# A change to a kernel

A Trainium2 kernel in Tile. Each change is traced through the code before it is run; then its result is given, and at the end why.

## The inputs

From the reference program:

~~~python
D_MODEL = 1024
BATCH = 1
SEQ = 512
DEPTH = 1
HEAD_DIM = 64
RWKV_WIDTH = D_MODEL // 2
RWKV_HEADS = RWKV_WIDTH // HEAD_DIM
DECAY_LORA = 64
ICLR_LORA = 64
RWKV_GN_EPS = 64e-5
NSA_WIDTH = D_MODEL // 4
NSA_HEADS = NSA_WIDTH // HEAD_DIM
N_BRANCH = 3
CMP_BLOCK = 32
CMP_STRIDE = 16
SEL_BLOCK = 64
SEL_TOPK = 16
WINDOW = 512
MEM_LEN = 256
MEM_WIDTH = D_MODEL // 4
MEM_HEADS = 4
MEM_HEAD_DIM = MEM_WIDTH // MEM_HEADS
MIX_WIDTH = RWKV_WIDTH + NSA_WIDTH + MEM_WIDTH
ROPE_THETA = 500000.0
ROPE_DIM = HEAD_DIM // 4
Q_BLOCK = 128
NORM_EPS = 1e-6
NEG_INF = -1e30
FORCE_SCORE = 1e4
RWKV_SIZES = (RWKV_WIDTH, RWKV_WIDTH, RWKV_WIDTH, RWKV_WIDTH, DECAY_LORA, ICLR_LORA)
NSA_SIZES = (NSA_WIDTH, NSA_WIDTH, NSA_HEADS * N_BRANCH) + (HEAD_DIM,) * 6
MEM_SIZES = (MEM_WIDTH, MEM_WIDTH)
RWKV_COLS = sum(RWKV_SIZES)
NSA_COLS = sum(NSA_SIZES)
MEM_COLS = sum(MEM_SIZES)
IN_COLS = RWKV_COLS + NSA_COLS + MEM_COLS
DEPTH_2 = 2
CHUNK = 64
QBLOCK = 128
EPS = 1e-6
SB_DH = 64
def setup_inputs(seed=0):
    out = dict(first_inputs(seed))
    for name, value in second_inputs(seed + 1).items():
        if name != "x":
            out[name + "_2"] = value
    return out
def setup_inputs(seed=0):
    import zlib
    import numpy as np
    out = dict(_drawn_inputs(seed))
    spreads = {}
    factors = {'rwkv_w_up': 8.0,
     'rwkv_k_k': 3.803,
     'rwkv_ln_w': 3.191,
     'rwkv_ln_b': 6.769,
     'nsa_gate_b': 4.463,
     'nsa_out_g': 2.962,
     'mem_out_g': 2.835,
     'ev_norm_2': 3.02,
     'diff_lq1_2': 8.0,
     'diff_subln_2': 5.265,
     'mla_g_cq_2': 8.0,
     'mla_g_ckv_2': 8.0,
     'od_norm_2': 6.231,
     'xa_norm_2': 8.0,
     'xa_mem_norm_2': 8.0,
     'final_norm_2': 2.845}
    for name, (base, spread) in spreads.items():
        noise = np.random.default_rng([zlib.crc32(name.encode()), seed]).standard_normal(out[name].shape)
        drawn = base * np.exp(spread * noise) if base else spread * noise
        out[name] = jnp.asarray(drawn.astype(out[name].dtype))
    for name, factor in factors.items():
        out[name] = (out[name] * factor).astype(out[name].dtype)
    return out
~~~

## The kernel

This version passes the check below. Parts that the changes do not touch are left out, as marked.

~~~python
import math
from collections import namedtuple
from contextlib import ExitStack, contextmanager
import numpy as np
import concourse.bass as bass
import concourse.tile as tile
from concourse import mybir
F32 = mybir.dt.float32
F32R = mybir.dt.float32r
BF16 = mybir.dt.bfloat16
AF = mybir.ActivationFunctionType
ALU = mybir.AluOpType
AX = mybir.AxisListType
P = 128
T = 512
# ... lines 16 to 19 left out
NCH = T // CH
MASKED = -float(2.0 ** 100)
EPS = 1e-6
# ... lines 23 to 28 stand in the diff
        "nsa_cmp_k_w2", "nsa_cmp_v_w1", "nsa_cmp_v_w2", "nsa_gate_b", "nsa_out_g", "mem_norm_g",
        "w_mem_kv", "mem_out_g", "w_out", "norm_final_g", "mem_2", "ev_norm_2", "ev_w_in_2",
        "diff_lq1_2", "diff_lk1_2", "diff_lq2_2", "diff_lk2_2", "diff_subln_2", "mla_g_cq_2",
        "mla_w_uq_2", "mla_g_ckv_2", "mla_w_ukv_2", "ev_w_out_2", "od_norm_2", "sb_w_in_2",
        "sb_w_out_2", "xa_norm_2", "xa_mem_norm_2", "xa_wq_2", "xa_wkv_2", "xa_wo_2", "mlp_norm_2",
        "mlp_w1_2", "mlp_w2_2", "final_norm_2"]
_VECS = [("rwkv_mu", 17), ("rwkv_w0", 4), ("rwkv_a0", 4), ("rwkv_k_k", 4), ("rwkv_k_a", 4),
# ... lines 36 to 38 left out
         ("xa_norm_2", 16), ("xa_mem_norm_2", 16), ("mlp_norm_2", 16), ("final_norm_2", 8)]
def _tables():
# ... lines 41 to 49 left out
    out["seg"] = np.broadcast_to((np.arange(T) % CH != 0), (P, T)).astype(np.float32)
# ... lines 51 to 53 left out
    u = np.arange(T)[None, :] - 3 * P
    out["dist"] = np.where((np.arange(T)[None, :] - 3 * P) // CH <= p // CH, -np.abs(p - u) * 8.0,
                           MASKED).astype(np.float32)
    blk = 16 * np.arange(32)[None, None, :] + 31
    tt = (np.arange(NT)[None, :, None] * P + np.arange(P)[:, None, None])
    ok = (blk <= tt) & (np.arange(32)[None, None, :] < 31)
    out["cmpmask"] = ok.reshape(P, NT * 32).astype(np.float32)
    def rope(theta, h):
        inv = (np.float32(theta) ** (-np.arange(h, dtype=np.float32) / np.float32(h))).astype(np.float32)
        ang = (np.arange(T, dtype=np.float32)[:, None] * inv[None, :]).astype(np.float32).astype(np.float64)
# ... lines 64 to 66 left out
    out["ropem"] = rope(10000.0, 32)
    return out
def tile_kernel(ctx, tc, a, cst, cols, out, dbg=None):
# ... lines 70 to 76 stand in the diff
    const = ctx.enter_context(tc.tile_pool(name="const", bufs=1))
# ... lines 78 to 87 stand in the diff
        return banks.tile([P, 512], F32, name="psc", tag="psc")
    def ps_f():
        return banks.tile([P, 512], F32, name="psf", tag="psf")
# ... lines 91 to 94 left out
    def ps_x():
        return of(ps_r, ps_c, ps_f)
    def ps_any():
        return of(ps_r, ps_c, ps_f, acc_ps)
    def paged(pool, tag, n):
        return lambda name, dt=F32: pool.tile([P, T], dt, name=name, tag=tag, bufs=n)
    px = paged(pages, "px", 8)
    def pair(name, dt=F32):
        t_ = pages.tile([P, 2, T], dt, name=name, tag="py", bufs=10)
        return t_[:, 0], t_[:, 1]
    role = {}
    def page(kind):
        def new(name, dt=F32):
# ... lines 108 to 115 stand in the diff
        return pair(name, F32R)
    @contextmanager
    def space(name, side, *kinds, wides=0, mem=0):
        with tc.tile_pool(name=name, bufs=1, side=side, reuse_waits="tile") as pool:
            for *ks, n in kinds:
                for k in ks:
                    role[k] = paged(pool, ks[0], n)
            if wides:
                role["wide"] = lambda name: pool.tile([P, 1024], F32, name=name, tag="wide", bufs=wides)
            if mem:
                role["mem"] = lambda name: pool.tile([P, 256], F32, name=name, bufs=1)
            yield
# ... lines 128 to 134 stand in the diff
    K = {}
    def load_const(n, new=pf):
        off, w = cols[n]
        K[n] = new("k_" + n)[:, :w] if w > P else small.tile([P, w], F32, name="k_" + n, bufs=1)
# ... lines 139 to 141 left out
    vec = const.tile([P, nvec], F32, name="vec")
    nc.scalar.dma_start(out=vec, in_=a["vecs"])
    off, w = cols["ident"]
    ident = const.tile([P, P], F32, name="ident")
# ... lines 146 to 152 left out
    ones = const.tile([P, 1], F32, name="ones")
    V.memset(ones, 1.0)
    lam = const.tile([P, 1], F32, name="lam")
# ... lines 156 to 166 stand in the diff
            V.tensor_tensor(out=lo, in0=src, in1=hi.bitcast(F32), op=ALU.subtract)
        else:
            S.activation(hi, src, AF.Copy, scale=scale)
            V.scalar_tensor_tensor(out=lo, in0=src, scalar=scale, in1=hi.bitcast(F32), op0=ALU.mult,
                                   op1=ALU.subtract)
    def wsplit(shape, loads):
        raw = wpool.tile(shape, F32, name="wraw", tag="wraw", bufs=2)
        for sel, src in loads:
            nc.sync.dma_start(out=sel(raw), in_=src)
        hi = wpool.tile(shape, F32R, name="whi", tag="whi", bufs=2)
        lo = wpool.tile(shape, F32R, name="wlo", tag="wlo", bufs=2)
        split(raw, hi, lo)
        return hi, lo
    def wunit(W, k0, nk, c0, w):
        rows = lambda k, n, c, w_: W[k * P:(k + n) * P, c:c + w_].rearrange("(k p) c -> p k c", p=P)
        if isinstance(c0, tuple):
            wh = w // len(c0)
            return wsplit([P, nk, w], [(lambda r, i=i: r[:, :, i * wh:(i + 1) * wh], rows(k0, nk, c, wh))
                                       for i, c in enumerate(c0)])
        return wsplit([P, nk, w], [(lambda r: r, rows(k0, nk, c0, w))])
    def proj_T(W, c0, w, X, evac, N=T, k0=0, bank=acc_ps, pre=()):
        nk = len(X)
# ... lines 189 to 193 left out
        for c, cw in parts:
            nm = cw // P
            accs = [bank() for _ in range(nm)]
            for u in range(0, nk, 4):
                hi, lo = pre[u // 4] if pre else wunit(W, k0 + u, 4, c, cw)
                for m in range(nm):
                    for k in range(4):
                        xh, xl = X[u + k]
# ... lines 202 to 210 left out
    def proj_N(W, c0, w, X, evac, ntok=NT, k0=0, bank=acc_ps):
        nk = len(X)
        for c in range(0, w, 256):
            cw = min(256, w - c)
            units = [wunit(W, k0 + u, 4, c0 + c, cw) for u in range(0, nk, 4)]
            for t in range(ntok):
                acc = bank()
                ts_ = slice(t * P, (t + 1) * P)
                for kk in range(nk):
                    hi, lo = units[kk // 4]
                    xh, xl = X[kk]
# ... lines 222 to 226 left out
    def proj_wide(W, c0, w, X, evac):
        nk = len(X)
        accs = [bank() for bank in (acc_ps, ps_f) for _ in range(2)]
        for u in range(0, nk, 2):
            hi, lo = wunit(W, u, 2, c0, w)
            for t in range(NT):
                ts_ = slice(t * P, (t + 1) * P)
                for k in range(2):
                    xh, xl = X[u + k]
# ... lines 236 to 242 left out
        V.tensor_scalar(dst, src, scale, eps, op0=ALU.mult, op1=ALU.add)
        return G.tensor_tensor(out=dst, in0=dst, in1=mhalf[:, :dst.shape[1]], op=ALU.pow)
    xT = []
    class Norm:
        def __init__(self, gname=None, g0=0, engines=(G,)):
# ... lines 248 to 251 left out
        def square(self, ss, j, x_, engines=None, scale=1.0):
# ... lines 253 to 257 left out
            else:
                sq = psq("sq")
# ... lines 260 to 277 left out
        def broadcast(self, rn):
# ... lines 279 to 281 left out
            rb = prb("rb")
# ... lines 283 to 312 left out
    class Last(Norm):
        def part(self, j):
            V.tensor_scalar(xT[j], xT[j], vcol("final_norm_2", j), None, op0=ALU.mult)
        def finish(self):
            _, rb = super().finish()
# ... lines 318 to 320 left out
    def out_proj(W, X, nm):
        def evac(j, ps):
            V.tensor_tensor(out=xT[j], in0=xT[j], in1=ps, op=ALU.add)
            nm.add(j)
        yield from proj_T(W, 0, D, X, evac, bank=ps_any)
    def softmax_map(ps, E, sm, scale=1.0):
        nm = small.tile([P, 1], F32, name="nm", tag="nm")
        V.tensor_reduce(nm, ps, axis=AX.X, op=ALU.max, negate=True)
        if not isinstance(scale, float) or scale != 1.0:
            V.tensor_scalar(nm, nm, scale, None, op0=ALU.mult)
        S.activation(E, ps, AF.Exp, bias=nm, scale=scale, accum_out=sm)
    def column(name):
        return small.tile([P, 1], F32, name=name, tag=name, bufs=6)
    def times_v(ps, E, n, v, w, eng=None):
# ... lines 335 to 341 left out
    def heads_rs(sq_of, n, dv, eps, new=psq):
        ss = small.tile([P, n], F32, name="nh_ss", tag="nh_ss" + new.__name__)
        sq = new("nh_sq")
# ... lines 345 to 353 left out
    def to_feature(srcs, dst, scale=None, bank=ps_x):
# ... lines 355 to 358 left out
    def stack_q(src, dst, scale=None):
# ... lines 360 to 367 left out
    def stack_v(src, dst, n, scale):
        d4 = dst[:, :n * P].rearrange("p (h s d) -> p h s d", s=2, d=64)
        s3 = src.rearrange("p (h d) -> p h d", d=64)
        S.activation(d4[:, :, 0], s3, AF.Copy, scale=scale)
        V.scalar_tensor_tensor(out=d4[:, :, 1], in0=s3, scalar=scale, in1=d4[:, :, 0].bitcast(F32), op0=ALU.mult,
                               op1=ALU.subtract)
    def whole_v(dst, po, hs, os_):
        S.copy(dst[hs], po[os_])
        V.tensor_tensor(out=dst[hs], in0=po[hs], in1=dst[hs], op=ALU.add)
    def stacked_qk(ps, q, k, lo, t, n, start=True, stop=False):
# ... lines 378 to 380 left out
    held = []
    def hold(job):
        held.append(job)
# ... lines 384 to 386 left out
    def load_x(each=lambda j: None):
        for j in range(KD):
            t_ = px("xT")
# ... lines 390 to 404 stand in the diff
                hm.append((hp[0][:, cs], hp[1][:, cs]))
            if known:
                pass
            elif q == 0:
                S.activation(ss, t_, AF.Square)
            else:
                S.activation(t_, t_, AF.Square)
                G.tensor_tensor(out=ss, in0=ss, in1=t_, op=ALU.add)
            yield
        if known:
            return
        pt = bank()
        for t in range(2):
            for i in range(2):
                PE.matmul(pt[:, t:t + 1], ss[:, 256 * i + t * P:256 * i + (t + 1) * P], ones, start=(i == 0),
                          stop=(i == 1))
        rn = res["rn"] = small.tile([P, 2], F32, name="mrn_" + name, bufs=1)
        rsqrt(rn, pt[:, :2], 1.0 / D, EPS)
# ... lines 423 to 429 stand in the diff
        V.tensor_copy(identb, ident)
        for n in ("causal", "strict", "chunk"):
# ... lines 432 to 436 left out
        for i in (1, 2):
            lql = pe("lam")
            lq, lk = lql[:, :64], lql[:, 64:128]
            for t_, n in ((lq, f"diff_lq{i}_2"), (lk, f"diff_lk{i}_2")):
                src = a[n]
                nc.sync.dma_start(out=t_, in_=bass.AP(tensor=src.tensor, offset=src.offset, ap=[[0, P], [1, 64]]))
# ... lines 443 to 446 left out
            e.append(e_)
        V.tensor_tensor(out=lam, in0=e[0], in1=e[1], op=ALU.subtract)
        V.tensor_scalar(lam, lam, lam_init, None, op0=ALU.add)
    def first_block():
        Y = [None] * KD
        mp, np_, late = {}, {}, []
        with space("first", "left", ("pf", "e", "o", NF - 1), ("vs", 4)), space("yb", "right", ("yb", 4)):
            with space("proj", "right", ("h", 16), ("rb", 1)):
                with space("pu", "left", ("u", 2), wides=1):
                    with space("feat", "left", ("ft", "ss", "sq", 6), ("ft1", 6), ("c", 3)):
                        W, nrm, pre = a["w_in"][0], [], []
                        nm = Norm("norm_in_g", 0, (G, V))
                        def start(j):
                            nm.part(j)
                            if j % 4 == 0:
                                pre.append(wunit(W, j, 4, 2048, 128))
                        load_x(start)
                        h = nm.h
                        def norms():
                            for j in range(KD):
                                nm.square(nm.ss, j, xT[j])
                            nrm.extend(nm.finish())
                        lora = pcs("lora")
                        run(shifted(h, nrm, W, 2048, 128, [lora], [16], norms, pre, ps_f))
                        xT.clear()
                        S.activation(lora[0:64], lora[0:64], AF.Tanh)
                        R = rwkv(h, nrm, W, lora, Y)
                        run(R.pairs())
# ... lines 475 to 481 stand in the diff
                run(R.chunks())
                run(nsa_proj(h, nrm, W, np_))
                run(memory_q(h, nrm, W, mp))
            with space("att", "right", ("nk", 4), ("e", 4), ("et", 4), ("mo", 6)):
                ng = nsa(np_, late)
# ... lines 487 to 492 stand in the diff
        second_pages()
        nm = Twice("norm_final_g", "ev_norm_2")
        run(out_proj(a["w_out"][0], Y, nm))
        return nm
    def by_row(dst, rb):
        def evac(m, ps):
            V.tensor_tensor(out=dst[m], in0=ps, in1=rb[:, :ps.shape[1]], op=ALU.mult)
        return evac
    def by_token(dst, rn, eng="a"):
        def evac(t, c, w, ps):
            if eng == "a":
                S.activation(dst(t, c, w), ps, AF.Copy, scale=rn[:, t:t + 1])
            else:
                V.tensor_scalar(dst(t, c, w), ps, rn[:, t:t + 1], None, op0=ALU.mult)
        return evac
    def shifted(h, nrm, W, c0, w, dst, mus, before=None, pre=(), bank=acc_ps):
        def evac(m, ps):
            if before:
                before()
            raw = px("raw")
            V.tensor_tensor(out=raw, in0=ps, in1=nrm[1], op=ALU.mult)
            df = px("df")
            G.tensor_tensor(out=df[:, 1:], in0=raw[:, :T - 1], in1=raw[:, 1:], op=ALU.subtract)
            S.mul(df[:, 0:1], raw[:, 0:1], -1.0)
            V.scalar_tensor_tensor(out=dst[m], in0=df, scalar=vcol("rwkv_mu", mus[m]), in1=raw, op0=ALU.mult,
                                   op1=ALU.add)
        yield from proj_T(W, c0, w, h, evac, bank=bank, pre=pre)
    Rwkv = namedtuple("Rwkv", "pairs inverse gates chunks")
    def rwkv(h, nrm, W, lora, Y):
# ... lines 522 to 550 left out
        KB, AR, vs, bo, pc, gt = [], [], [], [], [], []
        def pairs():
# ... lines 553 to 558 left out
            def features(j):
                rT, kT, vT = rkv[j]
                bank, new = ((ps_r, pft), (ps_c, pft1))[j % 2]
# ... lines 562 to 586 left out
                sq = new("ksq")
# ... lines 588 to 598 left out
                kb, ar = (pages.tile([P, NCH, 2, CH], F32, name=n, tag="py", bufs=10) for n in ("kb", "ar"))
# ... lines 600 to 619 left out
                V.tensor_tensor(out=r_, in0=c3(rT), in1=c3(Pb), op=ALU.mult)
                pbn = bank()
# ... lines 622 to 625 left out
                for l_, x_ in ((KB, kb), (AR, ar), (vs, vT), (bo, bon), (pc, pcj)):
                    l_.append(x_)
            run(project(0))
            for j in range(4):
                if j < 3:
                    run(project(j + 1))
                yield from features(j)
        def gates():
            gt.extend(px("gT") for _ in range(4))
# ... lines 635 to 640 stand in the diff
        wk = {}
        def inverse():
            Ld = wide("Ld").rearrange("p (i j) -> p i j", j=32)
# ... lines 644 to 663 left out
            for j in range(4):
                bs = slice(8 * j, 8 * j + 8)
                yb = pyb("Yb").rearrange("p (b x i) -> p b x i", x=2, i=32)
                V.tensor_tensor(out=yb, in0=Ys[:, :, bs].rearrange("p i b -> p b i")[:, :, None].to_broadcast(
# ... lines 668 to 670 left out
                Lx = page("lx")("Lx")[:, :256].rearrange("p (b t) -> p b t", t=32)
# ... lines 672 to 676 left out
                for hh in range(2):
# ... lines 678 to 680 left out
                    S.activation(yb[q0, :, 1], pl[q0, 1], AF.Copy, scale=-1.0)
                Yb.append(yb.rearrange("p b x i -> p b (x i)"))
        order = [(j + i, g) for j in (0, 2) for g in range(2) for i in range(2)]
        def prep(it):
            j, g = order[it]
            bank = ps_r
# ... lines 687 to 693 stand in the diff
            mask = lambda lo, p_: prm[p_, None, lo:lo + CH].to_broadcast([p_.stop, NB, CH])
            for h_, hs in enumerate(H):
                pk = b4(bank())
# ... lines 697 to 701 left out
            pt = b4(bank())
            for bi, c in enumerate(cs):
                PE.transpose(pt[0:64, bi], c3(vs[j])[:, c], ident)
            S.copy(VS[0:64], pt[0:64])
            yield
            pt = bank()
# ... lines 708 to 737 left out
        def scan(it):
            j, g = order[it]
            MM, Kn, VS, WT, Gn = wk.pop(it)
            bank = ps_c()
# ... lines 742 to 768 left out
            S.copy(ys[j][:, 256 * g:256 * g + 256], bank[:, 256:])
        def close(j):
# ... lines 771 to 774 left out
            yc = pcl("yc")
            V.tensor_tensor(out=c3(yc), in0=y3, in1=mean[:, :, None].to_broadcast([P, NCH, CH]), op=ALU.subtract)
            rs = heads_rs(c3(yc), NCH, CH, 64e-5, pcl)
            V.tensor_tensor(out=c3(yc), in0=c3(yc), in1=rs[:, :, None].to_broadcast([P, NCH, CH]), op=ALU.mult)
            yT = pcl("yT")
            for g_ in range(2):
# ... lines 781 to 783 left out
                for hs in H:
                    V.tensor_scalar(c3(yT)[hs, 4 * g_:4 * g_ + 4], pt[0:64, :, hs], vcol("rwkv_ln_w", j)[hs],
                                    vcol("rwkv_ln_b", j)[hs], op0=ALU.mult, op1=ALU.add)
# ... lines 787 to 793 stand in the diff
        def chunks():
            for it in range(AHEAD):
                yield from prep(it)
            for it in range(8):
                yield from scan(it)
                if it + AHEAD < 8:
                    yield from prep(it + AHEAD)
                if order[it][1]:
                    close(order[it][0])
                    yield
        return Rwkv(pairs, inverse, gates, chunks)
    def gate_silu2(x_, new):
        th = new("th")
        S.activation(th, x_, AF.Tanh, scale=0.5)
        V.scalar_tensor_tensor(out=x_, in0=th, scalar=1.0, in1=x_, op0=ALU.add, op1=ALU.mult)
    def gated_out(o, sg, late, y0, gname, oT):
        for q in range(2):
            pt = ps_f()
            for z in range(4):
                PE.transpose(pt[:, z * P:(z + 1) * P], oT[z % 2][:, (2 * q + z // 2) * P:(2 * q + z // 2 + 1) * P], ident)
# ... lines 814 to 820 stand in the diff
    def gated_nat(o, sg, late, y0, gname):
        for q in range(2):
# ... lines 823 to 829 stand in the diff
    def late_features(late, Y):
        for o, y0, gname in late:
            for i in range(2):
                Y[y0 + i] = ypair("y")
                to_feature([o[t // 2][:, (t % 2) * 256 + i * P:(t % 2) * 256 + (i + 1) * P] for t in range(NT)],
                           Y[y0 + i], vcol(gname, i), ps_f)
# ... lines 836 to 838 left out
    def nsa_proj(h, nrm, W, res):
        q = [pf("nq") for _ in range(2)]
        sg = [pf("nsg") for _ in range(2)]
        kv = [pf("nkv") for _ in range(NT)]
        yield from proj_N(W, 2176, 512, h, by_token(lambda t, c, w: half((q, sg)[c // 256], t), nrm[0]))
        yield from proj_wide(W, 2688, 396, h, by_token(lambda t, c, w: kv[t][:, :w], nrm[0]))
        res.update(q=q, sg=sg, kv=kv)
    def nsa(proj, late):
# ... lines 847 to 852 stand in the diff
        gs = small.tile([P, NT, 4, 3], F32, name="ngs", bufs=1)
        gs2 = gs.rearrange("p t h b -> p t (h b)")
        for t in range(NT):
            V.tensor_tensor(out=gs2[:, t], in0=kv[t][:, 0:12], in1=gb, op=ALU.add)
        S.activation(gs2, gs2, AF.Tanh, scale=0.5)
        V.tensor_scalar(gs2, gs2, 0.5, 0.5, op0=ALU.mult, op1=ALU.add)
        yield
        pt = ps_f()
        for t in range(NT):
            PE.transpose(pt[:, t * P:(t + 1) * P], kv[t][:, 12:140], ident)
        odds = pf("odds")
# ... lines 864 to 870 left out
        for n, r0, w1, w2 in (("k", 0, "nsa_cmp_k_w1", "nsa_cmp_k_w2"), ("v", 64, "nsa_cmp_v_w1", "nsa_cmp_v_w2")):
# ... lines 872 to 882 left out
            ph = ps_f()
# ... lines 884 to 933 left out
        V.tensor_reduce(mx, sc2, axis=AX.X, op=ALU.max)
        V.tensor_tensor(out=sc2, in0=sc2, in1=mx[:, :, None].to_broadcast([P, 16, 32]), op=ALU.subtract)
# ... lines 936 to 939 left out
        V.tensor_reduce(sm, sc2, axis=AX.X, op=ALU.add)
        V.tensor_scalar(sm, sm, 1e-30, None, op0=ALU.max)
        V.reciprocal(sm, sm)
        V.tensor_tensor(out=sm, in0=sm, in1=gs.rearrange("p t h b -> p (t h) b")[:, :, 0], op=ALU.mult)
# ... lines 944 to 946 left out
        for t in range(NT):
# ... lines 948 to 951 left out
            po = ps_f()
# ... lines 953 to 970 left out
        qr = [pnk("nqr", F32R) for i in range(4)]
        q_transposed((qr[:2], qr[2:]), lambda d_, p_: stack_q(p_, d_, 0.125))
        kr = {}
        for n, c0 in (("s", 140), ("w", 268)):
            pt = ps_f()
            for t in range(NT):
                PE.transpose(pt[0:64, t * P:(t + 1) * P], kv[t][:, c0:c0 + 64], ident)
            kr[n] = pgr("nk" + n, pmp)
# ... lines 979 to 981 left out
        yield
        for br, (n, c0) in enumerate((("s", 204), ("w", 332))):
# ... lines 984 to 990 stand in the diff
                    sm = column("sm")
                    softmax_map(ps[:, :n_], E[:, :n_], sm)
# ... lines 993 to 995 left out
                    po = times_v(ps, E, t + 1, lambda k: kv[k][:, c0:c0 + 64], 64,
                                 None)
                    V.scalar_tensor_tensor(out=oat(t)[:, hd], in0=po, scalar=rc, in1=oat(t)[:, hd], op0=ALU.mult,
                                           op1=ALU.add)
                    yield
        yield from gated_nat(o, sg, late, 4, "nsa_out_g")
    def memory_kv(res):
        M = {}
        yield from mem_norm("mem", "mem_norm_g", 0, M)
        hm, mrn, mrb = M["h"], M["rn"], M["rb"]
        kh = [pf("mkh", F32R) for _ in range(2)]
        kl = [pf("mkl", F32R) for _ in range(2)]
        vn = [pf("mvn", F32R) for _ in range(2)]
        half_ = lambda t_, i: t_[:, 256 * i:256 * i + 256]
        def k_evac(m, ps):
            kf = pf("mkf")[:, :256]
            V.tensor_tensor(out=kf, in0=ps, in1=mrb[:, :256], op=ALU.mult)
            stack_k(kf, [half_(kh[m], i) for i in range(2)], [half_(kl[m], i) for i in range(2)])
        yield from proj_T(a["w_mem_kv"][0], 0, 256, hm, k_evac, N=256)
        yield from proj_N(a["w_mem_kv"][0], 256, 256, hm, lambda t, c, w, ps: stack_v(ps, vn[t], 4, mrn[:, t:t + 1]),
                          ntok=2)
        res.update(kh=[half_(kh[i // 2], i % 2) for i in range(4)], kl=[half_(kl[i // 2], i % 2) for i in range(4)], vn=vn)
    def memory_q(h, nrm, W, res):
        q = [pmp("mq", F32R) for _ in range(4)]
        gt = [pf("mgt") for _ in range(2)]
        qsc = small.tile([P, NT], F32, name="mqsc", bufs=1)
        V.tensor_scalar(qsc, nrm[0], 0.125, None, op0=ALU.mult)
        yield from proj_T(W, 3084, 256, h, lambda m, ps: stack_q(ps, q[2 * m:2 * m + 2]))
        yield from proj_N(W, 3340, 256, h, by_token(lambda t, c, w: half(gt, t), nrm[0]))
        res.update(q=q, gt=gt, qsc=qsc)
    def memory(proj, late):
# ... lines 1027 to 1032 stand in the diff
            hs = H[hd % 2]
            Es = [pe("mE") for _ in range(2)]
            for t in range(NT):
                ps = ps_f()
                stacked_qk(ps, q[hd], kh[hd], kl[hd], t, 256, stop=True)
                E = half(Es, t)
                sm, rc = column("sm"), column("rc")
                softmax_map(ps[:, :256], E, sm, qsc[:, t:t + 1])
# ... lines 1041 to 1047 stand in the diff
                    PE.transpose(pt[:, t * P:(t + 1) * P], half(Es, t)[:, k * P:(k + 1) * P], ident)
                eh, el = pgr("mET", pet)
                split(pt, eh, el)
                vk = vn[k][:, hd * P:(hd + 1) * P]
                if k:
                    PE.matmul(po[0:64], vk[:, 0:64], el, start=False, stop=False)
                PE.matmul(po, vk, eh, start=k == 0, stop=k == 1)
                if not k:
                    PE.matmul(po[0:64], vk[:, 0:64], el, start=False, stop=False)
                yield
            whole_v(oT[hd // 2], po, hs, H[1 - hd % 2])
        yield from gated_out(o, gt, late, 6, "mem_out_g", oT)
    def rope_natural(src, nh, t, rp):
        co = rp[:, t, None, 0:32].to_broadcast([P, nh, 32])
        si = rp[:, t, None, 32:64].to_broadcast([P, nh, 32])
        tmp = pf("rm").rearrange("p (i h d) -> p i h d", i=4, d=32)
        tm = [tmp[:, i, 0:nh] for i in range(4)]
        x1, x2 = src[:, :, 0:32], src[:, :, 32:64]
        for tt_, (x_, y_), eng in zip(tm, ((x1, co), (x2, si), (x2, co), (x1, si)), (V, V, G, G)):
            eng.tensor_tensor(out=tt_, in0=x_, in1=y_, op=ALU.mult)
        V.tensor_tensor(out=x1, in0=tm[0], in1=tm[1], op=ALU.subtract)
        G.tensor_tensor(out=x2, in0=tm[2], in1=tm[3], op=ALU.add)
    def even_mixer(nm, nxt, kv0):
        W = a["ev_w_in_2"][0]
        rn, rb = nm.finish()
# ... lines 1073 to 1087 left out
        def diff_proj(i):
            def new(n):
                return [x_ for _ in range(n // 2) for x_ in ypair("aqk")] if i else [pf("aqk", F32R) for _ in range(n)]
# ... lines 1091 to 1093 left out
            def evac(m, ps):
                f = pf("af")
                V.tensor_tensor(out=f, in0=ps, in1=rb, op=ALU.mult)
                q = slice(4 * i + 2 * (m % 2), 4 * i + 2 * (m % 2) + 2)
                if m < 2:
                    stack_q(f, Q[q])
                else:
                    stack_k(f, KH[q], KL[q])
# ... lines 1102 to 1140 left out
        def mla_proj():
# ... lines 1142 to 1163 left out
            for hd in range(4):
                acc = acc_ps()
# ... lines 1166 to 1172 left out
            for t in range(NT):
                acc = acc_ps()
# ... lines 1175 to 1194 left out
            for hd in range(4):
                acc = acc_ps()
# ... lines 1197 to 1200 left out
            for t in range(NT):
                acc = acc_ps()
# ... lines 1203 to 1207 left out
        def mla_attention():
            qnT, knT, qr, kr, vn = (L[n] for n in ("qnT", "knT", "qr", "kr", "vn"))
            sc_ = 192.0 ** -0.5
            for hd in range(4):
                o = pot("lo")
                for t in range(NT):
# ... lines 1214 to 1218 left out
                    E = pe("lE")
# ... lines 1220 to 1231 left out
                hold(finish)
        run(diff_proj(0))
        run(diff_attention((0, 1)))
# ... lines 1235 to 1243 stand in the diff
        nx = nxt()
        run(out_proj(a["ev_w_out_2"][0], Y, nx))
        return nx
    def odd_mixer(nm, nxt, kv1):
        W = a["sb_w_in_2"][0]
        rn, rb = nm.finish()
# ... lines 1250 to 1254 left out
        V.tensor_scalar(qsc2, rn, 0.125, None, op0=ALU.mult)
        zero = pcs("zero")
        V.memset(zero, 0.0)
        def sb_proj(gq, R):
            n1, n2 = (pss, psq) if gq % 2 else (pf, pf)
            R["v"] = vn = [(pot if gq % 2 else pf)("svn", F32R) for _ in range(NT)]
            R["k"] = kh = [pf("skh", F32R) for _ in range(4)]
            R["l"] = kl = [n("skl", F32R) for n in (n2, n2, pf, pf)]
# ... lines 1263 to 1271 left out
            bank = acc_ps if gq else ps_any
# ... lines 1273 to 1275 left out
        def sb_attention(gq, R):
            qs, kh, kl, vn = (R[n] for n in "qklv")
            for pr in range(2):
                yf = prb("yf")
                for i in range(2):
                    hs = H[i]
                    po = ps_f()
# ... lines 1283 to 1304 left out
        def times_vt(po, t0, B, v):
            for k0 in range(0, t0 + 2, 2):
# ... lines 1307 to 1311 left out
                eh, el = pet("ETh", F32R), pet("ETl", F32R)
                split(pt[:, :n], eh[:, :n], el[:, :n])
                for k in (k0, k0 + 1):
# ... lines 1315 to 1318 left out
                    if k:
                        PE.matmul(po[0:64, ts_], vk[:, 0:64], el[:, es], start=False, stop=False)
                    PE.matmul(po[:, ts_], vk, eh[:, es], start=k == 0, stop=k == t0 + 1)
                    if not k:
                        PE.matmul(po[0:64, ts_], vk[:, 0:64], el[:, es], start=False, stop=False)
# ... lines 1324 to 1334 stand in the diff
        nx = nxt()
# ... lines 1336 to 1355 stand in the diff
        for z, (n, g, u) in enumerate(units):
# ... lines 1357 to 1363 stand in the diff
                for k in range(4):
                    x_ = hm[4 * u + k]
                    for i, (wi, xi) in enumerate(((0, 0), (0, 1), (1, 0))):
                        l_, r_ = cur[wi][:, k], x_[xi]
                        if n == "k":
                            l_ = l_[:, mc]
                        else:
                            l_, r_ = r_[:, mc], l_
                        PE.matmul(accs[m][:, :256], l_, r_, start=(u == k == i == 0), stop=(u == 1 and k == 3 and i == 2))
                    if k == 1:
                        yield
                if u == 1:
# ... lines 1376 to 1383 stand in the diff
        Y = [None] * KD
        qsc = small.tile([P, NT], F32, name="xqsc", tag="xqsc", bufs=2)
        V.tensor_scalar(qsc, rn, 0.0625, None, op0=ALU.mult)
        def xa_proj(hd, R):
            R["q"] = q = [pgr("xq", pf) for _ in range(2)]
            yield from proj_T(a["xa_wq_2"][i], 256 * hd, 256, h, lambda m, ps: split(ps, *q[m]),
                              bank=acc_ps if hd else ps_any)
# ... lines 1391 to 1397 stand in the diff
                ps = of(ps_r, ps_c)
                for z in range(2):
                    for n, (qi, ki) in enumerate(three):
                        PE.matmul(ps[:, :256], q[z][qi][:, t * P:(t + 1) * P], k_[ki][:, 256 * z:256 * z + 256],
                                  start=z == n == 0, stop=z == 1 and n == 2)
                Es.append(pe("xE"))
# ... lines 1404 to 1409 left out
            for z in range(2):
# ... lines 1411 to 1413 left out
                ET.append(pgr("xET", pet))
                split(pt, *ET[z])
            yield
            for m in range(2):
                po = ps_f()
# ... lines 1419 to 1435 left out
    def mlp(i, nm, nxt):
        rn, rb = nm.finish()
        h = nm.h
        def up(g, F):
            def evac(m, ps):
                s_ = pe("frelu")
                V.scalar_tensor_tensor(out=s_, in0=ps, scalar=0.0, in1=rb, op0=ALU.max, op1=ALU.mult)
                hi, lo = ypair("f")
                S.activation(hi, s_, AF.Square)
                G.tensor_tensor(out=s_, in0=s_, in1=s_, op=ALU.mult)
                V.tensor_tensor(out=lo, in0=s_, in1=hi.bitcast(F32), op=ALU.subtract)
                F.append((hi, lo))
            yield from proj_T(a["mlp_w1_2"][i], g * 1024, 1024, h, evac, bank=ps_any)
        def down(g, F, nx):
            def evac(j, ps):
                V.tensor_tensor(out=xT[j], in0=xT[j], in1=ps, op=ALU.add)
                if nx:
                    nx.add(j)
# ... lines 1454 to 1464 left out
    kvs = [{}, {}]
# ... lines 1466 to 1496 left out
    for n, t_ in _tables().items():
# ... lines 1498 to 1516 left out
~~~

## The check

Each version is built for the chip and then run in the instruction-level simulator with its race detector on. The run must end, and the outputs must be finite and agree with the reference within bounds. A version can fail by a data race, a semaphore race, a deadlock, NaN or inf, wrong values, a read of memory that it has not written, or a refusal by the build. The simulator fills memory that was never written with NaN and refuses most reads of bytes that still belong to an earlier tile. Tile gives a tile its slot at its first write; tiles of one tag take their slots in the order in which the code first writes them, while other ready work may be reordered; a deadlock over slots is found when the kernel is built.

## Change 1, to the kernel above

~~~diff
--- before.py
+++ after.py
@@ -23,6 +23,7 @@
 AHEAD = 2
 CUT = 12
 EARLY, EARLY0 = 30, 30
+EARLY_KV = (0,)
 FF = 4096
 _INS = ["x", "mem", "norm_in_g", "w_in", "rwkv_mu", "rwkv_w0", "rwkv_w_up", "rwkv_a0", "rwkv_a_up",
         "rwkv_k_k", "rwkv_k_a", "rwkv_r_k", "rwkv_ln_w", "rwkv_ln_b", "nsa_cmp_pos", "nsa_cmp_k_w1",
@@ -70,7 +71,7 @@
     nc = tc.nc
     PSUM = bass.MemoryType.PSUM
     V, S, G, PE = nc.vector, nc.scalar, nc.gpsimd, nc.tensor
-    NF, NX = (dbg or {}).get("npg", (17, 24))
+    NF, NX = (dbg or {}).get("npg", (13, 24))
     def tap(name, ap):
         if dbg is not None and name in dbg:
             nc.gpsimd.dma_start(out=dbg[name], in_=ap)
@@ -78,10 +79,17 @@
     small = ctx.enter_context(tc.tile_pool(name="small", bufs=4))
     wpool = ctx.enter_context(tc.tile_pool(name="wpool", bufs=2))
     pages = ctx.enter_context(tc.tile_pool(name="pages", bufs=1))
-    ps_acc = ctx.enter_context(tc.tile_pool(name="ps_acc", bufs=2, space=PSUM))
+    ps_acc = ctx.enter_context(tc.tile_pool(name="ps_acc", bufs=1, space=PSUM))
+    far = ctx.enter_context(tc.tile_pool(name="far", bufs=1, space=bass.MemoryType.DRAM))
     banks = ctx.enter_context(tc.tile_pool(name="banks", bufs=2, space=PSUM))
+    def ps_a():
+        return ps_acc.tile([P, 512], F32, name="acc", tag="acca")
+    def ps_b():
+        return ps_acc.tile([P, 512], F32, name="acc", tag="accb")
+    side = [0]
     def acc_ps():
-        return ps_acc.tile([P, 512], F32, name="acc", tag="acc")
+        side[0] += 1
+        return (ps_a, ps_b)[side[0] % 2]()
     def ps_r():
         return banks.tile([P, 512], F32, name="psr", tag="psr")
     def ps_c():
@@ -108,8 +116,8 @@
             return role[kind](name, dt)
         new.__name__ = kind
         return new
-    pf, ph, pe, pe1, pet, pot, pss, psq, prb, pcs, pvs, pft, pft1, pyb, pwk, pwt, pyn, pcl, pnk, pmp, pmo = map(
-        page, ("pf", "h", "e", "e1", "et", "o", "ss", "sq", "rb", "c", "vs", "ft", "ft1", "yb", "wk", "wt", "yn", "cl", "nk", "mp", "mo"))
+    pf, ph, pe, pe1, pet, pot, pss, psq, prb, pcs, pvs, pft, pft1, pyb, pwk, pwt, pyn, pcl, pnk, pmp, pmo, pxh, pxo = map(
+        page, ("pf", "h", "e", "e1", "et", "o", "ss", "sq", "rb", "c", "vs", "ft", "ft1", "yb", "wk", "wt", "yn", "cl", "nk", "mp", "mo", "xh", "xo"))
     def pgr(name, new):
         return (new(name + "h", F32R), new(name + "l", F32R))
     def ypair(name):
@@ -128,7 +136,7 @@
     def second_pages():
         role.clear()
         ctx.enter_context(space("second", "left", ("pf", NX), ("h", 16), ("e", "e1", 6), ("et", 4), ("o", 4),
-                                ("ss", 4), ("sq", 2), ("rb", 2), ("c", 2), mem=1))
+                                ("ss", 4), ("sq", 2), ("rb", 2), ("c", 2)))
     def wide(name):
         return role["wide"](name)
     H = (slice(0, 64), slice(64, 128))
@@ -156,11 +164,20 @@
     lam_init = 0.8 - 0.6 * math.exp(0.0)
     identb = const.tile([P, P], BF16, name="identb")
     maskb = {n: const.tile([P, P], BF16, name="mb_" + n) for n in ("causal", "strict", "chunk")}
+    memrb = const.tile([P, 256], F32, name="memrb")
     mhalf = const.tile([P, 64], F32, name="mhalf")
     V.memset(mhalf, -0.5)
     def run(g):
         for _ in g:
             pass
+    def stow(src, name):
+        dst = far.tile([P, T], F32, name="far_" + name)
+        nc.sync.dma_start(out=dst, in_=src)
+        return dst
+    def fetch(src, new, name):
+        dst = new(name)
+        nc.sync.dma_start(out=dst, in_=src)
+        return dst
     def split(src, hi, lo, scale=None):
         if scale is None:
             S.copy(hi, src)
@@ -390,15 +407,15 @@
             nc.sync.dma_start(out=t_, in_=a["x"][j * P:(j + 1) * P])
             xT.append(t_)
             each(j)
-    def mem_norm(name, gname, g0, res, bank=acc_ps):
+    def mem_norm(name, gname, g0, res, bank=acc_ps, new=pf):
         known = "rn" in res
-        ss = None if known else pf("mss")
+        ss = None if known else new("mss")
         hm = res["h"] = []
         for q in range(KD // 2):
-            t_ = pf("mT")
+            t_ = (pf if new is pf else pxo)("mT")
             nc.sync.dma_start(out=t_.rearrange("p (k c) -> p k c", k=2),
                               in_=a[name][q * 256:(q + 1) * 256].rearrange("(k p) c -> p k c", p=P))
-            hp = pgr("mh", pf)
+            hp = pgr("mh", new)
             for j in (2 * q, 2 * q + 1):
                 cs = slice(256 * (j % 2), 256 * (j % 2) + 256)
                 split(t_[:, cs], hp[0][:, cs], hp[1][:, cs], vcol(gname, g0 + j))
@@ -423,7 +440,7 @@
         pb = bank()
         for t in range(2):
             PE.transpose(pb[:, t * P:(t + 1) * P], rn[:, t:t + 1].to_broadcast([P, P]), ident)
-        rb = res["rb"] = pf("mrb") if name == "mem" else role["mem"]("mrb")
+        rb = res["rb"] = pf("mrb") if name == "mem" else memrb
         S.copy(rb[:, :256], pb[:, :256])
         yield
     def late_constants():
@@ -475,7 +492,7 @@
                     with space("inv", "left", ("lx", 2), wides=3):
                         run(memory_kv(mp))
                         run(R.inverse())
-                blk = space("blk", "left", ("wk", 8), ("wt", 2), ("yn", 2), ("cl", 4), ("mp", 4))
+                blk = space("blk", "left", ("wk", 4), ("wt", 2), ("yn", 2), ("cl", 5), ("mp", 4), ("xh", 8), ("xo", 2))
                 blk.__enter__()
                 run(R.gates())
                 late_constants()
@@ -487,6 +504,8 @@
                 next(ng)
                 run(memory(mp, late))
                 run(ng)
+                for i in EARLY_KV:
+                    run(cross_kv(i, kvs[i], True))
                 run(late_features(late, Y))
             blk.__exit__(None, None, None)
             load_x()
@@ -635,6 +654,7 @@
             yield from shifted(h, nrm, W, 1536, 512, gt, [12, 13, 14, 15])
             for j in range(4):
                 gate_silu2(gt[j], px)
+                gt[j] = stow(gt[j], "gt")
         St = [None] * 4
         ys = [None] * 4
         Yb = []
@@ -687,7 +707,7 @@
             cs = range(4 * g, 4 * g + 4)
             two = lambda t_: t_.rearrange("p c s t -> p c (s t)")
             h4 = lambda t_: t_.rearrange("p (h b t) -> p h b t", h=2, t=CH)
-            new = (px, pwk, pwk)[it % 3]
+            new = (pwk, px, px)[it % 3]
             MM, Lk, AL = (h4(t_) for t_ in (new("MM"), new("Lk"), pwt("AL")))
             VS, Kn = b4(new("VS")), b4(new("Kn"))
             An, LV, WT, Gn = AL[:, 0], AL[:, 1], Lk[:, 0], Lk[:, 1]
@@ -787,7 +807,7 @@
             bv = pcl("bv")
             V.tensor_tensor(out=bv, in0=vs[j], in1=head_bcast(bo[j], bv, ps_r), op=ALU.mult)
             G.tensor_tensor(out=yT, in0=yT, in1=bv, op=ALU.add)
-            V.scalar_tensor_tensor(out=yT, in0=yT, scalar=0.5, in1=gt[j], op0=ALU.mult, op1=ALU.mult)
+            V.scalar_tensor_tensor(out=yT, in0=yT, scalar=0.5, in1=fetch(gt[j], pcl, "gtb"), op0=ALU.mult, op1=ALU.mult)
             tap(f"y_{j}", yT)
             Y[j] = ypair("y")
             split(yT, Y[j][0], Y[j][1])
@@ -814,7 +834,7 @@
             p3, o3 = (t_.rearrange("p (a c) -> p a c", c=64) for t_ in (pt, o[q]))
             rs = heads_rs(p3, 8, 64, EPS, pf)
             V.tensor_tensor(out=o3, in0=p3, in1=rs[:, :, None].to_broadcast([P, 8, 64]), op=ALU.mult)
-            V.scalar_tensor_tensor(out=o[q], in0=o[q], scalar=0.5, in1=sg[q], op0=ALU.mult, op1=ALU.mult)
+            V.scalar_tensor_tensor(out=o[q], in0=o[q], scalar=0.5, in1=fetch(sg[q], pf, "sgb"), op0=ALU.mult, op1=ALU.mult)
             tap(f"{gname}_{q}", o[q])
         yield
         late.append((o, y0, gname))
@@ -823,7 +843,7 @@
             o3 = o[q].rearrange("p (a c) -> p a c", c=64)
             rs = heads_rs(o3, 8, 64, EPS, pf)
             G.tensor_tensor(out=o3, in0=o3, in1=rs[:, :, None].to_broadcast([P, 8, 64]), op=ALU.mult)
-            V.scalar_tensor_tensor(out=o[q], in0=o[q], scalar=0.5, in1=sg[q], op0=ALU.mult, op1=ALU.mult)
+            V.scalar_tensor_tensor(out=o[q], in0=o[q], scalar=0.5, in1=fetch(sg[q], pf, "sgb"), op0=ALU.mult, op1=ALU.mult)
             tap(f"{gname}_{q}", o[q])
         yield
         late.append((o, y0, gname))
@@ -847,6 +867,7 @@
         qn, sg, kv = proj["q"], proj["sg"], proj["kv"]
         for i in range(2):
             gate_silu2(sg[i], pe)
+            sg[i] = stow(sg[i], "nsg")
         gb = small.tile([P, 12], F32, name="ngb", bufs=1)
         src = a["nsa_gate_b"]
         nc.sync.dma_start(out=gb, in_=bass.AP(tensor=src.tensor, offset=src.offset, ap=[[0, P], [1, 12]]))
@@ -984,7 +1005,7 @@
             for t in range(NT):
                 n_ = (t + 1) * P
                 for hd in range(4):
-                    ps = ps_any()
+                    ps = ps_x()
                     stacked_qk(ps, qr[hd], *kr[n], t, max(n_, 256))
                     PE.matmul(ps[:, t * P:n_], identb, maskb["causal"], start=False, stop=True)
                     E = pe("E")
@@ -1027,6 +1048,7 @@
         kh, kl, vn, q, gt, qsc = (proj[n] for n in ("kh", "kl", "vn", "q", "gt", "qsc"))
         for i in range(2):
             gate_silu2(gt[i], pe)
+            gt[i] = stow(gt[i], "mgt")
         o = [pmo("mo") for _ in range(2)]
         oT = [pmo("moT") for _ in range(2)]
         for hd in range(4):
@@ -1041,7 +1063,7 @@
                 V.reciprocal(rc, sm)
                 V.tensor_scalar(E, E, rc, None, op0=ALU.mult)
                 yield
-            po = acc_ps()
+            po = ps_a()
             for k in range(2):
                 pt = ps_f()
                 for t in range(NT):
@@ -1235,9 +1257,9 @@
         run(diff_proj(1))
         run(mla_proj())
         run(diff_attention((2, 3)))
-        kv = cross_kv(0, kv0)
+        kv = iter(()) if 0 in EARLY_KV else cross_kv(0, kv0)
         for _ in range(EARLY0):
-            next(kv)
+            next(kv, None)
         run(mla_attention())
         run(kv)
         release()
@@ -1324,11 +1346,11 @@
                 yield
         R = [{} for _ in range(4)]
         run(sb_proj(0, R[0]))
-        kv = cross_kv(1, kv1)
+        kv = iter(()) if 1 in EARLY_KV else cross_kv(1, kv1)
         for gq in range(4):
             if gq == 3:
                 for _ in range(EARLY):
-                    next(kv)
+                    next(kv, None)
             run(sb_attention(gq, R[gq]))
             run(sb_proj(gq + 1, R[gq + 1]) if gq < 3 else kv)
         release()
@@ -1336,20 +1358,25 @@
         run(out_proj(a["sb_w_out_2"][0], Y, nx))
         return nx
     mem2 = {}
-    def cross_kv(i, res):
-        yield from mem_norm("mem_2", "xa_mem_norm_2", 8 * i, mem2)
+    def cross_kv(i, res, early=False):
+        if early:
+            yield from mem_norm("mem_2", "xa_mem_norm_2", 8 * i, mem2, ps_b, pxh)
+        else:
+            yield from mem_norm("mem_2", "xa_mem_norm_2", 8 * i, mem2)
         hm, mrn, mrb = mem2["h"], mem2["rn"], mem2["rb"]
         W = a["xa_wkv_2"][i]
         for n in "kv":
             res[n] = []
         def evac(n, half_, ps):
             if not half_:
-                res[n].append(pf("x" + n))
+                res[n].append((pxo if early else pf)("x" + n))
             dst = res[n][-1][:, 256 * half_:256 * half_ + 256]
             if n == "k":
                 V.tensor_tensor(out=dst, in0=ps, in1=mrb[:, :256], op=ALU.mult)
             else:
                 S.activation(dst, ps, AF.Copy, scale=mrn[:, half_:half_ + 1])
+            if early and half_:
+                res[n][-1] = stow(res[n][-1], "x" + n)
         units = [(n, g, u) for n in "kv" for g in range(4) for u in range(2)]
         load = lambda n, g, u: wunit(W, 4 * u, 4, (n == "v") * D + 256 * g, 256)
         w_ = load(*units[0])
@@ -1357,7 +1384,10 @@
             cur = w_
             if z + 1 < len(units):
                 w_ = load(*units[z + 1])
-            if u == 0:
+            if u == 0 and early:
+                accs = ps_b()
+                accs = [accs[:, :256], accs[:, 256:]]
+            elif u == 0:
                 accs = [acc_ps() for _ in range(2)]
             for m in range(2):
                 mc = slice(m * P, (m + 1) * P)
@@ -1376,8 +1406,6 @@
                     evac(n, m, accs[m][:, :256])
                 yield
     def cross(i, kv, nm, nxt):
-        if not kv:
-            run(cross_kv(i, kv))
         kT, vn = kv["k"], kv["v"]
         rn, rb = nm.finish()
         h = nm.h
@@ -1391,7 +1419,7 @@
         def xa_attention(hd, R):
             q, (k_, v_) = R["q"], (pgr("xs", pot) for _ in range(2))
             for src, dst in ((kT[hd], k_), (vn[hd], v_)):
-                split(src, *dst)
+                split(fetch(src, pf, "xkv") if i in EARLY_KV else src, *dst)
             three = ((0, 0), (0, 1), (1, 0))
             Es = []
             for t in range(NT):
~~~

### Trace

1. The main hunks in order:
- `EARLY_KV = (0,)` is new; `NF` goes 17 to 13.
- `ps_acc` becomes tags `acca` and `accb`, one bank each, alternated by `acc_ps`; DRAM pool `far` is new.
- Roles `xh` and `xo` are new; `mem=1` leaves `second`; `memrb` [128,256] F32 joins `const`; `stow` and `fetch` are new.
- `mem_norm` takes `new`: `mss` and the `mh` pairs come from it, `mT` from `pxo` when early.
- `blk`: wk 8 to 4, cl 4 to 5, plus xh 8 and xo 2.
- `cross_kv(0, kvs[0], True)` runs after `run(ng)`, before `blk` exits.
- Gates `gt`, `sg` (nsa and memory) are stowed, then fetched before use.
- `prep` takes its pages from `(pwk, px, px)`; nsa branches use `ps_x`; memory's `po` uses `ps_a`.
- Later `cross_kv(0)` becomes an empty iterator, with `next(kv, None)`.
- Early `cross_kv` puts both m halves in one `ps_b` bank and stows k and v; `xa_attention` fetches them.

2. PSUM space: `acca` 1 + `accb` 1 + three tags of `banks` times 2 = 8 banks. The memory has 8 per partition, so it fits.

3. SBUF space, in 2 KiB pages. `pages`: px 8 + py 10x2 = 28. Attention phase after the change: first 12 + vs 4 + yb 4 + att 18 + blk (4+2+2+5+4+8+2 = 27) = 65, so 93 pages = 190,464 B. `wpool`: six slots of 4x256x4 = 4096 B give 24,576 B. The passing code's `second` had 64 + 28 pages plus 1,024 B = 189,440 B. The change therefore raises the peak by 1,024 B in pages and 1,024 B in `const` for `memrb`. The full const and small lists are partly left out, so the total cannot be closed against the limit. The passing sum (189,440 + 24,576 B) already exceeds 208 KiB, so the limit of this build is not the Trainium skill's 208 KiB usable figure. A refusal stays possible but is unproven.

4. `stow`/`fetch`: does a DRAM round trip order itself? `far.tile` is a Tile tile with its own name, so the read after the write is a tracked dependency and Tile emits the wait. No `bufs` is given, so each variable-named or `name`d tile takes pool `bufs=1`. Its tag is either the name or the variable `dst`, and two stows named "gt" share one at least. Is `gt[0]` still live when `gt[1]` is stowed? The `gates` loop stows four "far_gt" tiles, all read only later in `close(j)`. The default tag is the variable name according to the language's description, yet `name=` is given. In the passing code tiles with `name=` and no tag (`"k_" + n`, `"mrn_" + name`) are told apart by name. By that reading `far_gt` has one slot for four live tiles, and `gt[1]`'s write would wait for `gt[0]`'s fetch in `close(0)`. Does that alone lock? On that reading `stow` of `gt[1]` waits for `fetch(gt[0])`; a DMA queue is in order of issue, and both use `nc.sync`, as do the intervening loads of `late_constants`. Whether the DRAM pool rotates slots like this is not printed, so this point is a suspicion pointing towards deadlock.

5. Slots of `xh` in the early `mem_norm`. `mem2 = {}` and this is its first use, so `known` is False and `ss = pxh("mss")` exists. KD = 1024/128 = 8, so q runs 0..3 and each trip makes `pgr("mh", pxh)`, two tiles. First writes in order:
- q=0: h0, l0, then ss by `S.activation(ss, t_, AF.Square)` (tiles 1, 2, 3).
- q=1: h1, l1 (4, 5).
- q=2: h2, l2 (6, 7).
- q=3: h3 (8), l3 (9).
The tag has `("xh", 8)`: eight slots for nine tiles.

6. Can one of the first eight be freed before l3 is written? For ss: its last readers are the `ones` matmuls after the loop. They need q=3's `G.tensor_tensor(out=ss, in0=ss, in1=t_)`, which needs `S.activation(t_, t_, AF.Square)`. That overwrites `t_` in place, so it must wait for the split's `V.scalar_tensor_tensor(out=lo, in0=src, ...)`, which reads `t_` and writes l3. So l3 waits for ss and ss waits for l3.

7. For h0, l0 through h3: every pair is in `hm` and read at `x_ = hm[4 * u + k]` for all 16 units, the last being ("v", 3, 1). These follow `rb` and the first group's u=1 trip, which reads hm[6] and hm[7], namely h3 and l3. Their releases lie after l3 is written. No slot can come free on any schedule, so the cycle is certain. The old code drew these from the larger `pf`, where nine fitted.

8. Slots of `xo` (2): `mT` for q=0,1 fill both; q=2 waits for q=0's square and add, which do not need q=2. Later k and v pages wait for the stow DMA of earlier ones. This rotation moves.

9. The early accumulation: `accs = [accs[:, :256], accs[:, 256:]]` in one bank, with unchanged `start=(u == k == i == 0)`. In unit u=0, m=0 starts and adds 12 matmuls; then m=1 issues its own start. The Trainium skill's PSUM page says `first_mm` clears the written bits of the whole 2 KiB bank over the quadrants written. At u=1 the first m=0 matmul has start False on cleared bits and overwrites, so m=0 keeps only the u=1 half of the contraction. On a chip that is a certain wrong value for half of k and v.

10. Remaining places. `px` in `prep`: `gt` pages are freed once stowed, so px has room in principle; the left-out lines hide the exact use. `memrb` is written by `S.copy(rb[:, :256], ...)` before `evac` reads it, and the later `cross_kv(1)` takes `known` and reads the same constant. `hm` is rebuilt from `pf` there, so no closed `xh` page is read. Memory's `ps_a` single bank: the next head's `po` waits for `whole_v`, which needs nothing newer.

11. Weighing: two faults stand. The one met first is the slot cycle of step 6, found when the kernel is built: nine live `xh` tiles against eight slots. The bank clear of step 9 would come into play only if the build got through. A space refusal cannot be excluded. The forecast is that the build will report a deadlock over slots.

Verdict before the run: it deadlocks (chance of passing: 2 in 100).

### Result

The version deadlocked.

~~~text
DeadlockException: Deadlock detected!
Tile mhl_4759 (needed by I-4761, InstTensorScalarPtr from kernel.py::187) is waiting for a slot of tag 'xh' of pool 'blk' (bufs=8); all of that tag's slots are held by mhh_4729, mhh_4738, mhh_4748, mhh_4758, mhl_4730, mhl_4739, mhl_4749, mss_4726.
Tile nkv_2871 (needed by I-3225, InstActivation from kernel.py::523) is waiting for a slot of tag 'pf' of pool 'first' (bufs=12); all of that tag's slots are held by mkh_1118, mkh_1119, mkl_1120, mkl_1121, mvn_1122, mvn_1123, nkv_2869, nkv_2870, nq_2865, nq_2866, nsg_2867, nsg_2868.
Tile psf_3466 (needed by I-3467, InstMatmult from kernel.py::396) is waiting for a slot of tag 'psf' (without tag= or offset=, a tile's tag is its name) of pool 'banks' (bufs=2); all of that tag's slots are held by psf_3107, psf_3108.
Tile whi_4780 (needed by I-4782, InstTensorCopy from kernel.py::183) is waiting for a slot of tag 'whi' (without tag= or offset=, a tile's tag is its name) of pool 'wpool' (bufs=2); all of that tag's slots are held by whi_3313, whi_3319.
Tile acc_3375 (needed by I-3376, InstMatmult from kernel.py::240) is waiting for a slot of tag 'accb' of pool 'ps_acc' (bufs=1); all of that tag's slots are held by acc_3323.
Tile wraw_4815 (needed by I-4816, InstDMACopy from kernel.py::192) is waiting for a slot of tag 'wraw' (without tag= or offset=, a tile's tag is its name) of pool 'wpool' (bufs=2); all of that tag's slots are held by wraw_4778, wraw_4784.
Tile acc_3401 (needed by I-3402, InstMatmult from kernel.py::240) is waiting for a slot of tag 'acca' of pool 'ps_acc' (bufs=1); all of that tag's slots are held by acc_3349.
If the tiles on a line above must be live at the same time, raise bufs= for their tag or give some of them another tag.
  line 1541, in kernel: with tile.TileContext(nc, schedule_with_timeline_sim=True) as tc, ExitStack() as ctx:
~~~

## Trying a fix

Steps 5 to 7 found the xh line: eight mh pages plus mss_4726 against bufs=8. The message's pf line is a second cycle. Setting NF to 13 leaves bufs=12; nkv_2871 needs a thirteenth page beside six mkh, mkl and mvn, two nq, two nsg and two nkv. Those six wait for memory, whose psf_3466 waits for psf_3107 and psf_3108, likely the proj_wide banks whose evacuation fills nkv. Both mgt pages would follow; stow comes too late for either gate. This repair shortens both lists without space: mss goes to xo, and nq, nsg and mgt go to px, idle after chunks. Each far tile gets its own tag, against the doubt of step 4. Step 9's start is mended too.

~~~diff
--- before.py
+++ after.py
@@ -171,6 +171,8 @@
         for _ in g:
             pass
+    stowed = []
     def stow(src, name):
-        dst = far.tile([P, T], F32, name="far_" + name)
+        stowed.append(name)
+        dst = far.tile([P, T], F32, name="far_" + name, tag=f"far{len(stowed)}")
         nc.sync.dma_start(out=dst, in_=src)
         return dst
@@ -410,5 +412,5 @@
     def mem_norm(name, gname, g0, res, bank=acc_ps, new=pf):
         known = "rn" in res
-        ss = None if known else new("mss")
+        ss = None if known else (pf if new is pf else pxo)("mss")
         hm = res["h"] = []
         for q in range(KD // 2):
@@ -858,6 +860,6 @@
         return pages[t // 2][:, (t % 2) * 256:(t % 2) * 256 + 256]
     def nsa_proj(h, nrm, W, res):
-        q = [pf("nq") for _ in range(2)]
-        sg = [pf("nsg") for _ in range(2)]
+        q = [px("nq") for _ in range(2)]
+        sg = [px("nsg") for _ in range(2)]
         kv = [pf("nkv") for _ in range(NT)]
         yield from proj_N(W, 2176, 512, h, by_token(lambda t, c, w: half((q, sg)[c // 256], t), nrm[0]))
@@ -1039,5 +1041,5 @@
     def memory_q(h, nrm, W, res):
         q = [pmp("mq", F32R) for _ in range(4)]
-        gt = [pf("mgt") for _ in range(2)]
+        gt = [px("mgt") for _ in range(2)]
         qsc = small.tile([P, NT], F32, name="mqsc", bufs=1)
         V.tensor_scalar(qsc, nrm[0], 0.125, None, op0=ALU.mult)
@@ -1400,5 +1402,6 @@
                         else:
                             l_, r_ = r_[:, mc], l_
-                        PE.matmul(accs[m][:, :256], l_, r_, start=(u == k == i == 0), stop=(u == 1 and k == 3 and i == 2))
+                        PE.matmul(accs[m][:, :256], l_, r_, start=(u == k == i == 0 and not (early and m)),
+                                  stop=(u == 1 and k == 3 and i == 2))
                     if k == 1:
                         yield
~~~

xh then holds exactly eight pages. In xo, mss takes one slot while mT rotates through the other. Before attention pf holds ten pages of twelve and px six of eight, all free before load_x. In the shared bank the first half's start clears the bits, so the second half's first write overwrites. No SBUF is added. The remaining risks are left-out nsa pages in pf, queue order inside that bank, and a space refusal from step 3. Chance of passing: 60 in 100.

The patched version stopped with an error in the simulator.

~~~text
RuntimeError: I-4835: start=False matmul into acc_4790 outside an open accumulation group in that PSUM bank (none started, already stopped, or the data belongs to another group): missing start=True?
~~~

### A second try, on top of the first

The build now passes, so both slot cycles are gone and a fault in the shared bank of step 9 shows; the first patch fell short there. I-4835 is a start=False matmul into acc_4790, likely the ps_b tile that early cross_kv cuts into two halves. At u=0, m=0 opens its group on columns 0 to 255. With `not (early and m)` the first matmul of m=1 goes to columns 256 to 511 with no group opened there, which the check refuses. The changed original opened the second group, but cleared the first one's bits while its u=1 half was outstanding. Both groups stay open across u, so each needs its own bank and its own start. ps_b with ps_f supplies two and leaves acca alone; the start predicate returns to the original.

~~~diff
--- before.py
+++ after.py
@@ -1388,6 +1388,5 @@
                 w_ = load(*units[z + 1])
             if u == 0 and early:
-                accs = ps_b()
-                accs = [accs[:, :256], accs[:, 256:]]
+                accs = [ps_b(), ps_f()]
             elif u == 0:
                 accs = [acc_ps() for _ in range(2)]
@@ -1402,6 +1401,5 @@
                         else:
                             l_, r_ = r_[:, mc], l_
-                        PE.matmul(accs[m][:, :256], l_, r_, start=(u == k == i == 0 and not (early and m)),
-                                  stop=(u == 1 and k == 3 and i == 2))
+                        PE.matmul(accs[m][:, :256], l_, r_, start=(u == k == i == 0), stop=(u == 1 and k == 3 and i == 2))
                     if k == 1:
                         yield
~~~

Each half now starts, accumulates over u=0 and u=1 and stops in a bank no other open group shares. The live count is one of one accb slot and one of two psf slots; the code's earlier psf users finish without these tiles, and late_features comes after them. PSUM stays at eight banks and SBUF is unchanged. What remains is a later fault in the DRAM round trips or in left-out lines. Chance of passing: 82 in 100.

The patched version passed the check.

The run confirms that both slot shortages are gone and the two accumulations come out right; the patched version was not run on a chip. The patch cures the faults, but gives up the single `ps_b` bank by also taking `ps_f`. No run tested the separate `far` tags or the move of `nq` alone.

The second try misplaces the refusal. "The first matmul of m=1 goes to columns 256 to 511 with no group opened there": the check goes by bank, and the numbers put I-4835 at the first `m=1` matmul of `u=1`, after `stop` for `m=0`. "Each needs its own bank" is thus false: on the chip one start at the first matmul of the bank would also serve two halves on disjoint columns. The reading of `psf_3107`, though, leans on left-out lines.

## Why change 1 failed

The rule for both slot tags is that tiles live together must fit the slots of their tag, unless an earlier one can be released without the tile that waits. It comes from the message and the code. Before the change `mss`, the `mh` pairs, the projections and the gates drew on larger `pf` tags: `NF - 1` was 16 in the first phase and `NX` 24 in the second.

The accumulation has a rule of its own. By the Trainium skill's PSUM page, `first_mm` clears the written bits of the whole bank over the quadrants written, so a second start while another group in that bank is unfinished makes its next matmul overwrite. Before the change each half had its own `acc_ps` tile. The first try's predicate removed that second start, but left `stop` on `m=0` at `u=1`, which closed the bank's group before the remaining `m=1` matmuls. The check refuses that; by the same page `last_mm` has no observable effect on the chip. Separate banks satisfy both.

On a chip. The build stops while the instructions are being ordered, so no program exists and nothing reaches a chip.

The trace in hindsight. Steps 5 and 6 decided it, and the message confirms their holders. The trace missed the independent `pf` shortage: step 3 used `first` 12 only as a page total.

Step 7, "read at `x_ = hm[4 * u + k]` for all 16 units, the last being ("v", 3, 1)": each entry of `hm` is read in 8 of the 16. The entries 0 to 3, which lie on h0, l0, h1 and l1, are read last in ("v", 3, 0). The conclusion stands.

Step 8, "q=2 waits for q=0's square and add": at q=0 the code only squares, with `S.activation(ss, t_, AF.Square)`; the add into `ss` starts at q=1. The `xo` rotation moves all the same.

Step 11, "two faults stand": three do, with `pf`.

Step 4 rested on a guess. The message confirms that an untagged tile's tag is its name, but shows no `far` line. The patched version gives each stow its own tag. Step 9's double start was not run; the patched version avoids it with two banks.

To carry over. When a change gives tiles a new small tag or cuts a shared one, count every tile of that tag that must be live together. Where a further tile waits for a slot, check that at least one holder can be released without it. Do this for the shrunken tag as well as for the new one. When two accumulations come to share a bank, follow each start and stop through the whole loop.
